# A change to a kernel

A Trainium2 kernel in Tile. Each change is traced through the code before it is run; then its result is given, and at the end why.

## The inputs

From the reference program:

~~~python
D_MODEL = 1024
BATCH = 1
SEQ = 2048
DEPTH = 1
DEC_BATCH = 1
DEC_SEQ = 32
PAST_LEN = 2048
CHUNK = 64
N_META = 16
HEAD_DIM = 64
SB_HEADS = 8
FOX_HEADS = 8
SB_WIDTH = SB_HEADS * HEAD_DIM
FOX_WIDTH = FOX_HEADS * HEAD_DIM
MIX_WIDTH = SB_WIDTH + FOX_WIDTH
IN_WIDTH = 4 * SB_WIDTH + 4 * FOX_WIDTH + FOX_HEADS
Q_BLOCK = 128
EPS = 1e-6
kernel_name = 'hymba_stickbreak_fox_stream_step'
_drawn_inputs = setup_inputs
def setup_inputs(seed: int = 0) -> dict:
    key = jax.random.key(seed)
    ks = jax.random.split(key, 14)
    nrm = jax.random.normal
    return {
        'x_prompt': nrm(ks[0], (BATCH, SEQ, D_MODEL), jnp.float32),
        'x_sample': nrm(ks[1], (DEC_BATCH, DEC_SEQ, D_MODEL), jnp.float32),
        'cache_a_k': nrm(ks[2], (DEPTH, DEC_BATCH, PAST_LEN, SB_HEADS, HEAD_DIM), jnp.float32),
        'cache_a_v': nrm(ks[3], (DEPTH, DEC_BATCH, PAST_LEN, SB_HEADS, HEAD_DIM), jnp.float32),
        'cache_b_k': nrm(ks[4], (DEPTH, DEC_BATCH, PAST_LEN, FOX_HEADS, HEAD_DIM), jnp.float32),
        'cache_b_v': nrm(ks[5], (DEPTH, DEC_BATCH, PAST_LEN, FOX_HEADS, HEAD_DIM), jnp.float32),
        'cache_b_logf': jax.nn.log_sigmoid(3.0 + nrm(ks[6], (DEPTH, DEC_BATCH, PAST_LEN, FOX_HEADS), jnp.float32)),
        'meta_tokens': nrm(ks[7], (N_META, D_MODEL), jnp.float32),
        'norm_g': 1.0 + 0.1 * nrm(ks[8], (DEPTH, D_MODEL), jnp.float32),
        'w_in': nrm(ks[9], (DEPTH, D_MODEL, IN_WIDTH), jnp.float32) * D_MODEL ** -0.5,
        'b_f': 2.0 + 2.0 * jax.random.uniform(ks[10], (DEPTH, FOX_HEADS), jnp.float32),
        'w_out': nrm(ks[11], (DEPTH, MIX_WIDTH, D_MODEL), jnp.float32) * MIX_WIDTH ** -0.5,
        'final_g': 1.0 + 0.1 * nrm(ks[12], (D_MODEL,), jnp.float32),
    }
def setup_inputs(seed=0):
    import zlib
    import numpy as np
    out = dict(_drawn_inputs(seed))
    spreads = {}
    factors = {'cache_a_k': 2.682, 'cache_b_logf': 23.356}
    for name, (base, spread) in spreads.items():
        noise = np.random.default_rng([zlib.crc32(name.encode()), seed]).standard_normal(out[name].shape)
        drawn = base * np.exp(spread * noise) if base else spread * noise
        out[name] = __import__('jax').numpy.asarray(drawn.astype(out[name].dtype))
    for name, factor in factors.items():
        out[name] = (out[name] * factor).astype(out[name].dtype)
    return out
~~~

## The kernel

This version passes the check below. Parts that the changes do not touch are left out, as marked.

~~~python
from contextlib import ExitStack
import concourse.bass as bass
import concourse.tile as tile
from concourse import mybir
from concourse._compat import with_exitstack
F32 = mybir.dt.float32
F32R = mybir.dt.float32r
BF16 = mybir.dt.bfloat16
AF = mybir.ActivationFunctionType
ALU = mybir.AluOpType
AX = mybir.AxisListType
PSUM = bass.MemoryType.PSUM
DRAM = bass.MemoryType.DRAM
NX = 2048
NS = 32
NM = 16
TQ = NX + NS
T = NX + NS + NM
D = 1024
KT = 8
NB = 16
NT = 17
SEC = 512
# ... lines 24 to 28 left out
ON_V = ('g0', 'g1')
# ... lines 30 to 34 left out
CH_Q = [(c * XQ, min(XQ, TQ - c * XQ)) for c in range(-(-TQ // XQ))]
CH_K = [(c * XK, min(XK, T - c * XK)) for c in range(-(-T // XK))]
# ... lines 37 to 49 left out
NOP = 2
# ... lines 51 to 65 left out
def rows_of(t):
    return 128 if t < NB else NS + NM
@with_exitstack
def trunk_step_kernel(ctx, tc, x_all, x_T, x_K, ca_kT, ca_v, cb_kT, cb_v, cb_lfT, norm_g, w_in, b_f, w_out,
# ... lines 70 to 73 left out
    def mark(name):
        marks.append((len(nc.cur_bb.bb.instructions), name))
    def dma(out, in_):
        nc.sync.dma_start(out=f32(out), in_=f32(in_))
    def sub(out, a, hi, eng=None):
        (eng or nc.vector).tensor_tensor(out, a, f32(hi), ALU.subtract)
    def zero(ap):
        nc.gpsimd.memset(f32(ap), 0.0)
    k_out, v_out = (ka_o, kb_o), (va_o, vb_o)
    cache_kT, cache_v = (ca_kT, cb_kT), (ca_v, cb_v)
    dram = ctx.enter_context(tc.tile_pool(name="dram", bufs=1, space=DRAM))
    def scratch(name, shape, dt=F32R):
        return dram.tile(shape, dt, tag=name, name=name)
# ... lines 87 to 93 stand in the diff
    gf_s = [scratch(f"gf_s{p}", [128, TQ], F32) for p in range(4)]
    m_s = [scratch(f"m_s{s}", [128, 4, TQ], F32) for s in range(2)]
    y1_s = scratch("y1_s", [TQ, D], F32)
    den_s = scratch("den_s", [8, TQ], F32)
    rd_s = scratch("rd_s", [8, TQ], F32)
    r_s = scratch("r_s", [NT, 128], F32)
    rooted = []
    r_row = r_s.rearrange("t p -> (t p)").unsqueeze(0)
    const = ctx.enter_context(tc.tile_pool(name="const", bufs=1))
# ... lines 103 to 116 left out
    smasks = const.tile([128, 2 * NS], BF16, name="smasks")
    smask = [smasks[:, 0:NS], smasks[:, NS:2 * NS]]
# ... lines 119 to 124 left out
    w_p = ctx.enter_context(tc.tile_pool(name="w_p", bufs=2))
    st_p = ctx.enter_context(tc.tile_pool(name="st_p", bufs=2))
    ps_a = ctx.enter_context(tc.tile_pool(name="ps_a", bufs=2, space=PSUM))
    ps_t = ctx.enter_context(tc.tile_pool(name="ps_t", bufs=2, space=PSUM))
    def constants():
# ... lines 130 to 133 left out
        dma(sf[:, :2 * NS], smask_c)
        dma(sf[0:8, 2 * NS:2 * NS + 128], pick_c)
        dma(rows6[64:70], rows_c)
        nc.vector.tensor_copy(ident_r, ident)
        nc.vector.tensor_copy(smasks, sf[:, :2 * NS])
        nc.vector.tensor_copy(pick, sf[0:8, 2 * NS:2 * NS + 128])
        dma(b_bc, b_f[0:1, :].broadcast_to([128, 8]))
        dma(den_s[:, NX:TQ], ones_t[0:8, :NS])
        one = stage("one", F32, "sg")[0:8, :SEC]
        nc.gpsimd.memset(one, 1.0)
        for c in range(0, T, SEC):
            n = min(SEC, T - c)
            dma(kb_s[:, 130:134, c:c + n], one[:, :n].unsqueeze(1).broadcast_to([8, 4, n]))
    def load_unit(src, cols, kt, nm, g=None, raw1=None):
        hi = w_p.tile([128, KT * 264], F32R, tag="whi", name=f"whi{nm}")
        lo = w_p.tile([128, KT * 264], F32R, tag="wlo", name=f"wlo{nm}")
        hi, lo = ([a[:, k * cols:(k + 1) * cols] for k in range(kt)] for a in (hi, lo))
        raw = {}
        def load(i):
            raw[i] = raw1 if i and raw1 is not None else w_p.tile([128, 4 * 264], F32, tag="wraw",
                                                                  name=f"wraw{nm}{i}", bufs=1)
            r3 = raw[i][:, :kt // 2 * cols].rearrange("p (k c) -> p k c", k=kt // 2)
            c = 0
            for a in src:
# ... lines 158 to 160 left out
        def split(i, ks=range(kt // 2)):
            for k in ks:
                r, j = raw[i][:, k * cols:(k + 1) * cols], i * kt // 2 + k
                if g is None:
                    nc.scalar.copy(hi[j], r)
                    sub(lo[j], r, hi[j])
                else:
                    nc.scalar.activation(hi[j], r, AF.Copy, scale=g[:, j:j + 1])
                    nc.vector.scalar_tensor_tensor(out=lo[j], in0=r, scalar=g[:, j:j + 1], in1=f32(hi[j]),
                                                   op0=ALU.mult, op1=ALU.subtract)
        if nm[:2] in FINE:
            part = [[lambda i=i: load(i)] + [lambda: None] * NOP + [lambda i=i, k=k: split(i, (k, k + 1)) for k in (0, 2)]
                    for i in range(2)]
            return (hi, lo), part[0] + part[1]
        return (hi, lo), [lambda: load(0), lambda: split(0), lambda: load(1), lambda: split(1)]
# ... lines 176 to 186 left out
    class Units:
# ... lines 188 to 190 left out
        def prepare(self, u):
            un, steps = self.unit(u)
            self.un.append(un)
            self.prep += steps
        def tick(self):
# ... lines 196 to 201 left out
            elif self.next and self.next.prep:
# ... lines 203 to 206 left out
    def mm3(out, a_h, a_l, b_h, b_l, cost):
        n = len(a_h)
        for k in range(n):
# ... lines 210 to 212 left out
            yield 3 * cost
# ... lines 214 to 224 left out
    class SecT(Units):
        def __init__(self, nm, base, chunks, src, acc, evac, ahead=None, lead=0):
            super().__init__()
            self.nm, self.base, self.chunks, self.src, self.acc, self.evac = nm, base, chunks, src, acc, evac
# ... lines 229 to 235 left out
        def first_x(self):
            if self.xs is None:
                self.xs = self.src(self.nm, *self.chunks[0])
        def run(self):
            todo = []
            nm, chunks, src = self.nm, self.chunks, self.src
# ... lines 242 to 252 left out
            for c, (a, n, us) in enumerate(seq):
                xflush()
                xh, xl, xr = xs
                if c < last:
                    xs = src(nm, *seq[c + 1][:2])
                elif self.next:
# ... lines 259 to 261 left out
                for i, (p, b, m) in enumerate(order):
# ... lines 263 to 266 left out
                    ps = self.acc.tile([128, SEC], F32, tag="acc", name=f"psT{nm}_{b}_{p}")
                    hi, lo = self.un[p // 2]
                    pc = slice((p % 2) * 128, (p % 2) * 128 + 128)
                    yield from late(mm3(ps[:, :m], [hi[k][:, pc] for k in ks_], [lo[k][:, pc] for k in ks_],
# ... lines 271 to 275 left out
                    todo.append(put)
# ... lines 277 to 280 left out
    def stage(nm, dt=F32, tag=None):
        return st_p.tile([128, SEC + 4], dt, tag=tag, name=nm)
    def stage2(nm, n):
        t = st_p.tile([128, 2 * SEC], F32R, tag="hl", name=nm).rearrange("p (x n) -> p x n", x=2)
        return t[:, :, :n]
    def evac_q(s):
        def f(ps, p, a, n, xr):
            hl = stage2(f"q{s}{p}_{a}", n)
            hi, lo = hl[:, 0], hl[:, 1]
            qf = stage(f"qf{s}{p}_{a}", F32, "kt")[:, :n]
            nc.vector.scalar_tensor_tensor(out=qf, in0=ps[:, :n], scalar=0.125, in1=xr, op0=ALU.mult, op1=ALU.mult)
            nc.scalar.copy(hi, qf)
            sub(lo, qf, hi)
            for i in range(2):
                dma(q_s[s][p][i, :, a:a + n].rearrange("(x d) t -> d x t", x=2), hl[64 * i:64 * i + 64])
        return f
    def evac_k(s):
        def f(ps, p, a, n, xr):
            hl = stage2(f"kx{s}{p}_{a}", n)
            lo, hi = hl[:, 0], hl[:, 1]
            kf = stage(f"kf{s}{p}_{a}", F32, "kt")[:, :n]
            nc.vector.tensor_tensor(kf, ps[:, :n], xr, ALU.mult)
            nc.scalar.copy(hi, kf)
            sub(lo, kf, hi)
            for i in range(2):
                dma(k_s[s][p][i, 0:128, a:a + n].rearrange("(x d) t -> d x t", x=2), hl[64 * i:64 * i + 64])
            dma(k_out[s][p * 128:p * 128 + 128, a:a + n], kf)
        return f
    class SecV(Units):
        def __init__(self, s, chunks, src, acc):
            super().__init__()
            self.s, self.chunks, self.src, self.acc, self.raw1 = s, chunks, src, acc, None
            self.next = None
        def unit(self, u):
# ... lines 315 to 317 left out
            if s and u == 0:
                cols.append(w_in[:, 2 * SECS:2 * SECS + 8])
            return load_unit(cols, 264 if s and u == 0 else 256, KT, f"v{s}{u}", g_col, self.raw1 if u == 0 else None)
        def first_x(self):
            if self.xs is None:
                self.xs = self.src(f"v{self.s}", *self.chunks[0])
        def evac(self, ps, u, t, r, c):
            s = self.s
            assert t in rooted
            vt = stage(f"vt{s}{u}{t}", F32, "kt")[:r, :256]
            nc.scalar.activation(vt, ps[:r, :256], AF.Copy, scale=r_all[:r, t:t + 1])
# ... lines 329 to 339 stand in the diff
            self.done = False
            while len(self.un) < 2:
                self.prepare(len(self.un))
                if len(self.un) == 1:
                    self.ready()
            self.first_x()
            xs = self.xs
            for i, (a, n) in enumerate(chunks):
                xflush()
                xh, xl, _ = xs
                if i + 1 < len(chunks):
                    xs = self.src(f"v{s}", *chunks[i + 1])
                elif self.next:
# ... lines 353 to 357 left out
                for j, (t, u) in enumerate(order):
# ... lines 359 to 363 left out
                    hi, lo = self.un[u]
                    c = hi[0].shape[1]
                    ps = self.acc.tile([128, SEC], F32, tag="acc", name=f"psv{s}{u}{t}")
                    yield from late(mm3(ps[:r, :c], [xh(k, t * 128, r) for k in ks_],
                                        [xl(k, t * 128, r) for k in ks_], hi, lo, c / 2.4), todo,
                                    None, self.tick)
                    todo.append(lambda ps=ps, u=u, t=t, r=r, c=c: self.evac(ps, u, t, r, c))
# ... lines 371 to 376 left out
    def ahead_g(p, a, n):
# ... lines 378 to 382 left out
        og.append((o, rb))
    def invert():
        a, b = den_s.rearrange("h t -> (h t)"), rd_s.rearrange("h t -> (h t)")
        n = 8 * TQ // 128
# ... lines 387 to 406 left out
    def decay(past):
# ... lines 408 to 410 left out
        nc.vector.tensor_tensor(fl, fl, b_bc.unsqueeze(1).broadcast_to([128, NT, 8]), ALU.add)
        nc.scalar.activation(e[0], f2, AF.Abs)
        nc.scalar.activation(e[0], e[0], AF.Exp, scale=-1.0)
        nc.vector.tensor_scalar(e[1], e[0], 1.0, None, ALU.add)
# ... lines 415 to 419 left out
        nc.vector.tensor_tensor(e[1], e[1], e[2], ALU.add)
        nc.vector.tensor_scalar(f2, f2, 0.0, None, ALU.min)
        nc.vector.tensor_tensor(f2, f2, e[1], ALU.subtract)
        dma(lf_o[0:NX].rearrange("(t p) h -> p t h", p=128), fl[:, :NB, :])
        dma(lf_o[NX:T], fl[:NS + NM, NB, :])
# ... lines 425 to 427 left out
        pt = ps_t.tile([128, SEC], F32, tag="pt", name="ptf_t")
        r = NS + NM
        nc.tensor.transpose(pt[:8, :r], fl[:r, NB, :], ident[:r, :r])
        tail = const.tile([8, r], F32, name="lf_tail")
        nc.vector.tensor_copy(tail, pt[:8, :r])
        def run(segs, put, nm, gap):
            init = None
            for j, (src, c, n) in enumerate(segs):
                dc = stage(f"dc{nm}{j}", F32, "kt")[:8]
                if init is None:
# ... lines 438 to 440 left out
                nc.vector.tensor_tensor_scan(out=dc[:, 1:n + 1], data0=ones_t[:8, 0:1].broadcast_to([8, n]), data1=src(n),
                                             initial=dc[:, 0:1], op0=ALU.mult, op1=ALU.add)
                init = dc[:, n:n + 1]
                hl = stage2(f"d{nm}{j}", n)[:8]
                dh, dl = hl[:, 0], hl[:, 1]
                nc.vector.tensor_copy(dh, dc[:, :n])
                sub(dl, dc[:, :n], dh)
                put(dh, dl, c, n)
                yield gap
        def put_p(dh, dl, c, n):
            dma(kb_s[:, 128, c:c + n], dh)
            dma(kb_s[:, 129, c:c + n], dl)
        def put_s(dh, dl, c, n):
            dma(ds_hs[:, c:c + n], dh)
            dma(ds_ls[:, c:c + n], dl)
        def from_tok(t4):
            def f(n):
                pt = ps_t.tile([128, SEC], F32, tag="pt", name=f"ptf{t4}")
                for t in range(4):
                    nc.tensor.transpose(pt[:8, t * 128:t * 128 + 128], fl[:, t4 + t, :], ident)
                return pt[:8, :n]
            return f
        yield from run([(from_tok(4 * j), j * SEC, SEC) for j in range(4)] + [(lambda n: tail[:, NS:], TQ, NM)],
            put_p, "p", 1)
        yield 2
        yield from run([(lambda n: tail[:, :NS], 0, NS)] +
            [(lambda n, j=j: past[:, j * SEC:j * SEC + n], NS + j * SEC, SEC) for j in range(4)], put_s, "s", 1)
    def newton(a, rr, b, ss):
        nc.vector.tensor_scalar(a, ss, 1.0 / D, EPS, ALU.mult, ALU.add)
# ... lines 470 to 473 left out
        nc.vector.tensor_scalar(b, b, -0.5, 1.5, ALU.mult, ALU.add)
        nc.vector.tensor_tensor(rr, rr, b, ALU.mult)
    class Pace:
        def __init__(self, gen):
            self.gen, self.have, self.done, self.spent = gen, 0.0, False, 0.0
        def advance(self, cost):
            self.have -= cost
# ... lines 481 to 491 left out
    def halve(src, h, l, ks, eng=None):
        def part(k):
            nc.scalar.copy(h()[:, k], src()[:, k])
            sub(l()[:, k], src()[:, k], h()[:, k], eng)
        return [lambda k=k: part(k) for k in ks]
    def pairs(n, m):
        return [slice(k, k + m) for k in range(0, n, m)]
    def stream(nm, a, n):
        t = {}
        eng = nc.vector if nm in ON_V else nc.gpsimd
        n0 = n if n <= XC else 256
        def tile(tag, n, dt=F32R, w=KT * XC, bufs=2):
            if tag not in t:
                t[tag] = x_p.tile([128, w], dt, tag=tag, name=f"{tag}{nm}_{a}", bufs=bufs)
            return t[tag][:, :KT * n].rearrange("p (k t) -> p k t", k=KT)
# ... lines 507 to 509 left out
        def part(tag, i=0):
            return tile(tag + "t", n - n0, w=KT * 48, bufs=1) if i else tile(tag, n0)
# ... lines 512 to 519 left out
        steps = halve(raw, lambda: part("xh"), lambda: part("xl"), pairs(KT, XP), eng)
        if n0 < n:
            steps += halve(lambda: raw(1), lambda: part("xh", 1), lambda: part("xl", 1), pairs(KT, KT), eng)
        splitting(load, steps)
        def at_(tag):
            return lambda k, c, m: (part(tag)[:, k, c - a:c - a + m] if c - a < n0 else
                                    part(tag, 1)[:, k, c - a - n0:c - a - n0 + m])
        return at_("xh"), at_("xl"), lambda c, m: rr()[:, c - a:c - a + m]
    def r2k(tag, nm, bufs=None):
        return at.tile([128, SEC], F32R, tag=tag, name=nm, bufs=bufs)
    def f2k(tag, nm, bufs=None):
        return at.tile([128, SEC], F32, tag=tag, name=nm, bufs=bufs)
    def wtile(nm):
        return at.tile([128, SEC + 1], F32, tag="w", name=nm, bufs=8)
    def two(nm):
        return at.tile([128, 2 * SEC + 2], F32, tag="mb", name=nm)
    def ptile(nm, n, r=128, dt=F32):
        return hp.tile([128, SEC + NM], dt, tag="k2", name=nm, bufs=6)[:r, :n]
# ... lines 538 to 544 stand in the diff
        return hp.tile([128, SEC], F32R, tag="q2", name=nm, bufs=4)
    def halves(h):
        i = h % 2
        return slice(64 * i, 64 * i + 64), slice(64 - 64 * i, 128 - 64 * i)
    def out_half(po, pr, other, nm):
        t = f2k("ot", f"ot{nm}", 1)
        nc.scalar.copy(t[pr], po[other])
        nc.vector.tensor_tensor(t[pr], po[pr], t[pr], ALU.add)
        return t
    def meta_pv(po, vm, src):
# ... lines 555 to 572 stand in the diff
            self.nm = f"{'ab'[s]}{h}"
            self.k, self.k2, self.v = [], [], []
        def chunk(self, c):
            s, p, i, nm = self.s, self.p, self.i, self.nm
            k = kctile(f"kc{nm}_{c}")
            dma(k[:, :SEC], k_s[s][p][i, 0:128, c * SEC:c * SEC + SEC])
            dma(k[:, SEC:], k_s[s][p][i, 0:128, TQ:T])
            self.k.append(k)
            vs = v_s[s][self.h // 4]
# ... lines 582 to 591 stand in the diff
            dma(k2[:, :SEC], k_s[1][p][i, 64:134, c * SEC:c * SEC + SEC])
            dma(k2[:, SEC:], k_s[1][p][i, 64:134, TQ:T])
            self.k2.append(k2)
    def sb_row(ps, n, prev, pn, nm, more=0, w=None, share=0):
        mb = two(f"mb{nm}").rearrange("p (x n) -> p x n", x=2)
        nc.gpsimd.memset(mb[:, 0, 0:1], 1.0)
        nc.scalar.activation(mb[:, 0, 1:n + more + 1], ps, AF.Sigmoid, scale=-1.0)
        nc.scalar.activation(mb[:, 1, 1:n + more + 1], ps, AF.Sigmoid)
        w = wtile(f"w{nm}") if w is None else w
        init = ones_t[:, 0:1] if prev is None else prev[:, pn:pn + 1]
# ... lines 602 to 608 left out
    E0 = (nc.vector.tensor_copy, nc.gpsimd.tensor_copy, nc.scalar.copy)[EP]
    qz = []
    SLOT = (1, 0, 2, 3)
    class SbGroup:
# ... lines 613 to 615 left out
        def load(self):
# ... lines 617 to 621 left out
            self.sm = at.tile([128, 2, 4, NM + 1], F32, tag="smeta", name=f"sme{self.nm}")
            zero(self.sm[:, 0, :, 0:1])
            self.p0 = at.tile([128, 4, NM + 1], F32, tag="p0", name=f"p0{self.nm}", bufs=1)
            zero(self.p0)
        def scores(self, out, b, k, mask=None):
            bs = slice(b * 128, b * 128 + 128)
            nc.tensor.matmul(out, self.qa[:, bs], k, start=True, stop=False)
            nc.tensor.matmul(out, self.qb[:, bs], k, start=False, stop=mask is None)
            if mask is not None:
                nc.tensor.matmul(mask, ident16, mask16[0], start=False, stop=True)
        def sets(self):
# ... lines 633 to 639 stand in the diff
            gr, kc = self.gr, self.kc
            if b == 4:
                return self.meta_a()
            off = b * 128 if kc == gr.g else 0
            s0 = min(off, 256)
            v0, nv = off - s0, SEC - off
            nm = f"{gr.nm}_{kc}_{b}"
            ps = ps_s.tile([128, SEC], F32, tag="s", name=f"s{nm}")
            k, diag = gr.hd.k[kc], kc == gr.g
            m = NM if diag and b else 0
            gr.scores(ps[:, :SEC - s0 + m], b, k[:, s0:SEC + m], ps[:, v0:v0 + 128] if diag else None)
            if m and b == 1:
                gr.scores(ps[:, SEC - s0 + NM:SEC - s0 + 2 * NM], 0, k[:, SEC:])
                m = 2 * NM
            w, rest = sb_row(ps[:, v0:v0 + nv + m], nv, *gr.prev[b], nm, m, None, SH.get(b, 0) if nv == SEC else 0)
            if m:
                i = SLOT[b]
                (nc.vector.tensor_copy, nc.gpsimd.tensor_copy, nc.scalar.copy)[ES](gr.sm[:, :, i:i + m // NM, 1:], rest.rearrange("p x (b m) -> p x b m", m=NM))
# ... lines 658 to 660 left out
            self.w.append(w)
            self.off.append(off)
        def meta_a(self):
            gr, nm = self.gr, self.gr.nm
            sm = gr.sm
            self.wm = wm = at.tile([128, 4, NM + 1], F32, tag="wm", name=f"wm{nm}", bufs=1)
            nc.vector.tensor_tensor_scan(out=wm.rearrange("p b m -> p (b m)"), data0=sm[:, 0].rearrange("p b m -> p (b m)"),
                                         data1=gr.p0.rearrange("p b m -> p (b m)"), initial=ones_t[:, 0:1],
                                         op0=ALU.mult, op1=ALU.add)
            nc.gpsimd.tensor_tensor(wm[:, :, :NM], wm[:, :, :NM], sm[:, 1, :, 1:], ALU.mult)
        def b(self, i):
            gr, kc = self.gr, self.kc
# ... lines 673 to 688 stand in the diff
            for b in range(4):
                nc.tensor.transpose(pt[:NM, b * 128:b * 128 + 128], self.wm[:, SLOT[b], :NM], ident)
            pv = meta_pv(gr.po, gr.hd.vm, pt[:NM, :])
            pr, other = halves(gr.hd.h)
            def fin():
                pv()
                t = out_half(gr.po, pr, other, gr.nm)
# ... lines 696 to 698 left out
    NK = 256
    class Sample:
        def __init__(self, s, k4):
            self.s, self.k4, self.nm = s, k4, f"x{s}{k4}"
        def tile(self, tag, shape, dt=F32):
            return at.tile(shape, dt, tag=f"x{tag}", name=f"{tag}{self.nm}_{self.c}", bufs=1)
        def first(self):
            s, k4 = self.s, self.k4
            pair = slice(2 * k4, 2 * k4 + 2)
            self.qb = []
            for part in range(2):
                a = self.tile(f"qb{part}", [128, 2, 128], F32R)
                zero(a)
                for pp in range(2):
                    for i in range(2):
                        c = (2 * pp + i) * 32
                        dma(a[64 * i:64 * i + 64, pp, c:c + 32],
                            q_s[s][2 * k4 + pp, i, 64 * part:64 * part + 64, NX:TQ])
                self.qb.append(a)
                yield 0.0
            self.kx, self.vx = self.tile("kx", [128, 2, 2, NK], F32R), self.tile("vx", [128, 2, 2, NK], F32R)
            for part in range(2):
                r0 = 64 - 64 * part
                for i in range(2):
                    dma(self.kx[64 * i:64 * i + 64, part, :, :NS],
                        k_s[s][pair, i, r0:r0 + 64, NX:TQ].rearrange("p d t -> d p t"))
# ... lines 725 to 731 stand in the diff
            nc.gpsimd.memset(self.st[:, 0:1], -NEG if s else 1.0)
            zero(self.st[:, 2:3])
        def load(self, v, c):
            if c <= NX // NK:
                ks, r0 = (c - 1) * NK, self.k4 * 256
                if v:
                    self.vr = self.tile("vr", [128, 2, NK])
# ... lines 739 to 742 left out
        def decays(self, n):
            if self.s == 1:
                self.dd = self.tile("pt", [128, 2, NK], F32R)
                ks = NS + (self.c - 1) * NK if self.c else 0
                for i, d in enumerate((ds_hs, ds_ls)):
                    dma(self.dd[4 * i:4 * i + 4, 0, :n], d[4 * self.k4:4 * self.k4 + 4, ks:ks + n])
        def convert(self, v, c, i):
            if not 0 < c <= NX // NK:
# ... lines 751 to 758 left out
            (nc.vector.tensor_copy, nc.scalar.copy)[EC](x[:, 0, i], r[:, i])
            sub(x[:, 1, i], r[:, i], x[:, 0, i], nc.gpsimd)
            if i:
                self.load(v, c + 1)
        def scores(self, n):
            s, st, nm = self.s, self.st, f"{self.nm}_{self.c}"
# ... lines 765 to 777 left out
            if s == 0:
                sb_row(ps, n, st, 0, nm, 0, w)
                nc.vector.tensor_copy(st[:, 0:1], w[:, n:n + 1])
                return
            old, new = (st[:, (self.c + i) % 2:(self.c + i) % 2 + 1] for i in range(2))
            den, mx, al, sm = (st[:, i:i + 1] for i in range(2, 6))
# ... lines 784 to 787 left out
            nc.vector.scalar_tensor_tensor(out=den, in0=den, scalar=al, in1=sm, op0=ALU.mult, op1=ALU.add)
        def turn(self, n):
            nm = f"{self.nm}_{self.c}"
            pt = ps_t.tile([128, SEC], F32, tag="pt", name=f"pt{nm}")
            r = min(n, 128)
            for j in range(0, n, 128):
                nc.tensor.transpose(pt[:r, j:j + 128], self.w[:, j:j + r], ident)
            n = max(n, 128)
            x = self.pt = self.tile("pt", [128, 2, NK], F32R)
            nc.scalar.copy(x[:r, 0, :n], pt[:r, :n])
            sub(x[:r, 1, :n], pt[:r, :n], x[:r, 0, :n])
        def values(self, n):
            nm, x, v, acc = f"{self.nm}_{self.c}", self.pt, self.vx, self.acc
            po = ps_t.tile([128, SEC], F32, tag="pt", name=f"po{nm}")[:, :NK]
            r = min(n, 128)
            nb = n // r
            for j in range(nb):
                hi, lo = x[:r, 0, j * 128:j * 128 + 128], x[:r, 1, j * 128:j * 128 + 128]
                nc.tensor.matmul(po, hi, v[:r, 0, j], start=(j == 0), stop=False)
                nc.tensor.matmul(po, hi, v[:r, 1, j], start=False, stop=False)
                nc.tensor.matmul(po, lo, v[:r, 0, j], start=False, stop=(j + 1 == nb))
            for h in range(4):
                hs = slice(32 * h, 32 * h + 32)
                a, p = acc[hs], po[hs, h * 64:h * 64 + 64]
                if self.s == 0:
                    nc.vector.tensor_tensor(a, a, p, ALU.add)
                else:
                    nc.vector.scalar_tensor_tensor(out=a, in0=a, scalar=self.st[hs, 4:5], in1=p,
                                                   op0=ALU.mult, op1=ALU.add)
        def out(self):
            s, k4, nm, acc = self.s, self.k4, self.nm, self.acc
            if s == 1:
                rden = self.st[:, 6:7]
                nc.vector.reciprocal(rden, self.st[:, 2:3])
                nc.vector.tensor_scalar(acc, acc, rden, None, ALU.mult)
            yield 0.0
            pt = ps_t.tile([128, SEC], F32, tag="pt", name=f"pto{nm}")
            nc.tensor.transpose(pt[:64, :128], acc, ident)
            ot = self.tile("pt", [128, 2, NK], F32R).bitcast(F32)[:64, 0, :128].rearrange("p (h q) -> p h q", h=4)
            nc.scalar.copy(ot, pt[:64, :128].rearrange("p (h q) -> p h q", h=4))
            for h in range(4):
                i = h % 2
                dma(o_s[s][2 * k4 + h // 2][64 * i:64 * i + 64, NX:TQ], ot[:, h, :])
        def run(self):
            self.c = 0
            yield from self.first()
# ... lines 834 to 836 left out
            for self.c in range(NX // NK + 1):
                c, n = self.c, NK if self.c else NS
# ... lines 839 to 852 left out
    def sb_main():
        heads = sb_heads
        done = []
        for i in range(2):
            z = q2tile(f"qz{i}")
            zero(z[0:64])
            qz.append(z)
        plan = []
        for h, hd in enumerate(heads):
            for g in range(4) if h < 7 else (3, 2, 1, 0):
                gr = SbGroup(hd, g)
                gr.fin = lambda o: finished(o)
                plan += [(st, gr) for st in gr.sets()]
        pre = {}
        starts, first = {}, {}
        for n, (st, o) in enumerate(plan):
# ... lines 869 to 871 left out
        for j, o in enumerate(groups):
            at_ = starts[groups[j - 1]] if j else -1
            pre.setdefault(at_, []).append(o.load)
            h, g = o.hd.h, o.g
            if h + 1 < 8:
                pre.setdefault(starts[o] + (1 if g else 0), []).append(lambda hd=heads[h + 1], c=g: hd.chunk(c))
# ... lines 878 to 880 left out
        pend = []
        def finished(o):
            if o.hd.i == 1:
                done.append((o.hd.p, o.g))
        first_a = []
        for n, (st, _) in enumerate(plan):
            first_a += [(n, st, i) for i in range(max(st.na, st.nb))]
        second, t = [], 0
        def sample():
            for k4 in range(2):
                yield from Sample(0, k4).run()
                done.extend((2 * k4 + i, 4) for i in range(2))
# ... lines 893 to 905 stand in the diff
                    mark(f"s{st.gr.hd.h}")
                if i == 0:
                    for f in pre.get(n, []):
                        f()
                if i < st.na:
                    st.a(i)
                    cost += 450
                if i + 1 == st.na:
                    second += [(t + 1 + SKEW, st, k) for k in range(st.nb)]
            if t % KX == 2:
                next(smp, None)
            t += 1
            yield cost, [done.pop(0) for _ in range(len(done))], (len(first_a) - t) * 1316.0
        for f in pend:
            f()
        for _ in smp:
            pass
        yield 0.0, done, 1.0
# ... lines 924 to 930 stand in the diff
            dma(self.q2[0:64], q_s[1][hd.p][hd.i, 0:64, gs])
            nc.gpsimd.memset(f32(self.q2[64:66]), 1.0)
            self.mx = hp.tile([128, 4, 5], F32, tag="mx", name=f"mx{self.nm}")
            nc.gpsimd.memset(self.mx, NEG)
        def load_s(self):
            hd, gs = self.hd, slice(self.g * SEC, self.g * SEC + SEC)
            self.qa = qatile(f"qa{self.nm}")
            dma(self.qa, q_s[1][hd.p][hd.i, :, gs])
        def m_step(self, kc, b):
# ... lines 940 to 943 left out
            if diag and b == 0:
                ps = ps_t.tile([128, SEC], F32, tag="pt", name=f"psm{nm}")
                nc.tensor.matmul(ps[:, :NM], q2[0:66, bs], k2[0:66, SEC:], start=True, stop=True)
                nc.vector.tensor_reduce(mx[:, 0, 4:5], ps[:, :NM], AX.X, ALU.max)
            off = b * 128 if diag else 0
            m = NM if diag and b else 0
            s0 = min(off, 256)
            v0, nv = off - s0, SEC - off
            ps = ps_t.tile([128, SEC], F32, tag="pt", name=f"sm{nm}_{kc}_{b}")
# ... lines 953 to 960 left out
        def m_end(self):
            pt = ps_t.tile([128, SEC], F32, tag="pt", name=f"ptm{self.nm}")
            nc.tensor.matmul(pt[:70].rearrange("p (b q) -> p b q", b=4), self.nmx,
                             ident_r.unsqueeze(1).broadcast_to([128, 4, 128]), start=True, stop=True)
            nc.vector.tensor_tensor(self.q2[64:70].rearrange("p (b q) -> p b q", b=4),
                                    pt[64:70].rearrange("p (b q) -> p b q", b=4),
                                    rows6[64:70].unsqueeze(2).broadcast_to([6, 4, 128]), ALU.mult)
# ... lines 968 to 990 stand in the diff
            nc.tensor.matmul(ps[:NM], hd.k[self.g][:, SEC:], self.qa, start=True, stop=False)
            nc.tensor.matmul(ps[:NM], hd.k2[self.g][:, SEC:], self.q2[0:70], start=False, stop=True)
            pf = wtile(f"pf{nm}_m")
            nc.scalar.activation(pf[:NM, :SEC], ps[:NM], AF.Exp)
            pv = meta_pv(self.po, hd.vm, pf[:NM, :SEC])
            nc.gpsimd.tensor_tensor(self.acc[:NM, :SEC], self.acc[:NM, :SEC], pf[:NM, :SEC], ALU.add)
            pr, other = halves(hd.h)
            def fin():
                pv()
                t = out_half(self.po, pr, other, nm)
                dma(o_s[1][hd.p][pr, self.g * SEC:self.g * SEC + SEC], t[pr])
                return 1, split
            def split():
                dh, dl = r2k("pth", f"dh{nm}"), r2k("ptl", f"dl{nm}")
                nc.scalar.copy(dh, self.acc)
                sub(dl, self.acc, dh)
                return LD, lambda: total(dh, dl)
            def total(dh, dl):
                pd = ps_t.tile([128, SEC], F32, tag="pt", name=f"pd{nm}")
                nc.tensor.matmul(pd, ones_r[:, :128], dh, start=True, stop=False)
                nc.tensor.matmul(pd, ones_r[:, :128], dl, start=False, stop=True)
                den = stage(f"den{nm}", F32, "sg")[0:1, :SEC]
                nc.scalar.copy(den, pd[0:1])
                dma(den_s[hd.h:hd.h + 1, self.g * SEC:self.g * SEC + SEC], den)
            return fin
    def fx_main():
# ... lines 1017 to 1019 left out
        for gi, gr in enumerate(groups):
            for kc in range(gr.g, 4):
                for b in range(4):
                    ms.append((gi, kc, b))
                    ss.append(("s", gi, kc, 3 - b))
            ss.append(("m", gi))
# ... lines 1026 to 1033 left out
        def load_m(gi):
            if gi < len(groups) and gi not in loaded:
                loaded.add(gi)
# ... lines 1037 to 1043 left out
        pend = []
        smp = (c for k4 in range(2) for c in Sample(1, k4).run())
        for n in range(-LEAD, len(ss) + 3):
            cost = 0.0
# ... lines 1048 to 1052 left out
            if mi < len(ms) and is_s:
# ... lines 1054 to 1062 left out
                cost += 250
# ... lines 1064 to 1069 left out
            elif late_m:
                late_m()
                late_m = None
            if 0 <= n < len(ss):
                x = ss[n]
                if x[0] == "s":
                    gi, kc, j = x[1:]
                    gr = groups[gi]
                    if kc == gr.g and j == 3:
                        if gr.g == 0:
                            mark(f"f{gr.hd.h}")
                        if gi + 1 < len(groups):
                            groups[gi + 1].load_s()
                        assert gr.hd.h < 7 or v0.done
# ... lines 1084 to 1090 stand in the diff
                    cost += 440
            if n >= 0 and n % KX == 2:
                next(smp, None)
            while pend and pend[0][0] <= n:
                more = pend.pop(0)[1]()
                if more:
                    pend.append((n + more[0], more[1]))
                    pend.sort(key=lambda x: x[0])
                cost += 430
            yield cost
        for _ in smp:
            pass
        while pend:
            more = pend.pop(0)[1]()
            if more:
                pend.append((0, more[1]))
    def mix_a(p, a, n):
        o, gf = (f32(q2tile(f"{x}{p}_{a}"))[:, :n] for x in ("oa", "gfa"))
        dma(o, o_s[0][p][:, a:a + n])
# ... lines 1110 to 1117 left out
    def out_load(s, c):
        a = c * SEC
        n = min(SEC, TQ - a)
# ... lines 1121 to 1126 left out
        else:
            def tile(tag, dt=F32R, bufs=2):
                if tag not in t:
                    t[tag] = x_p.tile([128, KT * XC], dt, tag=tag, name=f"m{tag}{s}_{a}", bufs=bufs)
                return by_k(t[tag])
# ... lines 1132 to 1137 left out
    def out_b():
# ... lines 1139 to 1141 left out
        def ahead(a, r, us):
            y = ptile(f"yb{a}_{us.start}", SEC, r)
            dma(y, x_all[a:a + r, us])
            ys.append(y)
        def evac(ps, a, r, us):
            y = ys.pop(0)
            nc.vector.tensor_tensor(y, ps[:r], y, ALU.add)
# ... lines 1149 to 1151 left out
        for j, c in enumerate(seq):
# ... lines 1153 to 1159 left out
            elif 1 < j < 4:
                loads.append(out_load(1, seq[j + 1]))
            elif j == 4:
                order = [(b, u) for u in range(2) for b in cur]
                ahead_last()
            for i, ((a, r, mh, ml), u) in enumerate(order):
# ... lines 1166 to 1170 left out
                ps = ps_a.tile([128, SEC], F32, tag="acc", name=f"psy{a}_{u}")
                yield from late(mm3(ps[:r], mh(), ml(), *un[u], 216), todo, lambda a=a, r=r, us=us: ahead(a, r, us),
                                ob.tick)
                todo.append(lambda ps=ps, a=a, r=r, us=us: evac(ps, a, r, us))
# ... lines 1175 to 1177 left out
    class Last:
# ... lines 1179 to 1188 left out
        def evac(self, ps, a, r, u):
            self.flush()
            y = self.ys[a, u]
            if u == 0:
                self.v[a] = at.tile([128, 6], F32, tag="rsl", name=f"rsl{a}", bufs=4)
            v = self.v[a]
            nc.vector.tensor_tensor(y, ps[:r], y, ALU.add)
# ... lines 1196 to 1200 left out
            nc.vector.tensor_tensor(ss, ss, v[:r, 1:2], ALU.add)
            newton(x, rr, b, ss)
            for u in range(2):
# ... lines 1204 to 1207 left out
                self.out.append((y_o[a:a + r, us], y))
        def chunk(self, c):
# ... lines 1210 to 1216 left out
            for i, ((a, r, mh, ml), u) in enumerate(order):
                if u and not self.fg:
                    oa.ready()
                    self.fg = w_p.tile([128, 4 * 264], F32, tag="wraw", name="fg", bufs=1)[:, :D]
# ... lines 1221 to 1225 left out
                ps = ps_a.tile([128, SEC], F32, tag="acc", name=f"psl{a}_{u}")
                yield from late(mm3(ps[:r], mh(), ml(), *self.un[u], 216), todo, nxt, oa.tick)
                todo.append(lambda ps=ps, a=a, r=r, u=u: self.evac(ps, a, r, u))
# ... lines 1229 to 1248 left out
    with ExitStack() as es:
        ps_1 = es.enter_context(tc.tile_pool(name="ps_1", bufs=4, space=PSUM))
        xes = [ExitStack() for _ in CH_R]
        xres, xroot = [None] * len(CH_R), [None] * len(CH_R)
        for c in reversed(range(len(CH_R))):
            a, n = CH_R[c]
            pool = xes[c].enter_context(tc.tile_pool(name=f"xt{c}", bufs=1))
# ... lines 1256 to 1262 left out
        n_p = n_es.enter_context(tc.tile_pool(name="n_p", bufs=2))
        def feed():
            todo = []
            for t in range(NT):
# ... lines 1267 to 1275 left out
                nc.scalar.copy(xh, raw)
                sub(xl, raw, xh)
# ... lines 1278 to 1280 left out
                nc.gpsimd.tensor_tensor(sq[0], sq[0], sq[1], ALU.add)
                nc.gpsimd.tensor_tensor(sq[0][:, :2 * r], sq[0][:, :2 * r], sq[0][:, 2 * r:], ALU.add)
                out = n_p.tile([128, 128], F32, tag="ss", name=f"ss{t}", bufs=3)[:, :r]
                nc.gpsimd.tensor_tensor(out, sq[0][:, :r], sq[0][:, r:2 * r], ALU.add)
# ... lines 1285 to 1287 left out
                def root(t=t, r=r, ss=out):
                    pt = ps_t.tile([128, SEC], F32, tag="pt", name=f"ptx{t}")
                    nc.tensor.matmul(pt[:r, 0:1], ss, ones_t[:, 0:1], start=True, stop=True)
                    v = n_p.tile([128, 2], F32, tag="rs", name=f"rs{t}")
                    newton(v[:r, 0:1], r_all[:r, t:t + 1], v[:r, 1:2], pt[:r, 0:1])
# ... lines 1293 to 1297 left out
            pt = ps_t.tile([128, SEC], F32, tag="pt", name="ptr")
# ... lines 1299 to 1315 left out
        warm = ps_1.tile([128, SEC], F32, tag="acc", name="warm")
# ... lines 1317 to 1350 left out
        for i, c in enumerate(q1.run()):
            if i in (64, 80, 96, 127):
                xes[(64, 80, 96, 127).index(i)].close()
            if i == 80:
                hp = hp_es.enter_context(tc.tile_pool(name="hp", bufs=2, side="right", reuse_waits="tile"))
# ... lines 1356 to 1363 left out
            if i == 127:
                x_p = hp_es.enter_context(tc.tile_pool(name="x_p", bufs=2, side="right", reuse_waits="tile"))
# ... lines 1366 to 1370 left out
    at = at_es.enter_context(tc.tile_pool(name="at", bufs=2, reuse_waits="tile"))
# ... lines 1372 to 1438 left out
    for (start, name), (stop, _) in zip(marks, marks[1:]):
# ... lines 1440 to 1447 left out
def kernel(x_prompt, x_sample, cache_a_k, cache_a_v, cache_b_k, cache_b_v, cache_b_logf,
# ... lines 1449 to 1485 left out
    for name, v in ins.items():
        v = _np.ascontiguousarray(v)
        arrays[f"in_{name}_dram"] = v
        args.append(nc.dram_tensor(f"in_{name}_dram", v.shape, _mybir.dt.from_np(v.dtype), kind="ExternalInput").ap())
    for i, shape in enumerate(_OUTS):
        args.append(nc.dram_tensor(f"out_{i}_dram", shape, F32, kind="ExternalOutput").ap())
# ... lines 1492 to 1505 left out
~~~

## The check

Each version is built for the chip and then run in the instruction-level simulator with its race detector on. The run must end, and the outputs must be finite and agree with the reference within bounds. A version can fail by a data race, a semaphore race, a deadlock, NaN or inf, wrong values, a read of memory that it has not written, or a refusal by the build. The simulator fills memory that was never written with NaN and refuses most reads of bytes that still belong to an earlier tile. Tile gives a tile its slot at its first write; tiles of one tag take their slots in the order in which the code first writes them, while other ready work may be reordered; a deadlock over slots is found when the kernel is built.

## Change 1, to the kernel above

~~~diff
--- before.py
+++ after.py
@@ -87,7 +87,8 @@
     q_s = [scratch(f"q_s{s}", [4, 2, 128, TQ]) for s in range(2)]
     kb_s = scratch("kb_s", [8, 134, T])
     k_s = [scratch("k_s0", [4, 2, 128, T]), kb_s.rearrange("(p i) d t -> p i d t", i=2)]
-    v_s = [[scratch(f"v_s{s}{u}", [T, 4, 128]) for u in range(2)] for s in range(2)]
+    v_s = [[scratch(f"v_s{s}{u}", [TQ, 2, 128], F32) for u in range(2)] for s in range(2)]
+    ve_s = [[scratch(f"ve_s{s}{u}", [NS + NM, 4, 128]) for u in range(2)] for s in range(2)]
     ds_hs = scratch("ds_hs", [8, NS + NX])
     ds_ls = scratch("ds_ls", [8, NS + NX])
     o_s = [[scratch(f"o_s{s}{p}", [128, TQ], F32) for p in range(4)] for s in range(2)]
@@ -329,11 +330,14 @@
             if c == 264:
                 nc.scalar.activation(fl[:r, t, :], ps[:r, 256:264], AF.Copy, scale=r_all[:r, t:t + 1])
             dma(v_out[s][t * 128:t * 128 + r, u * 256:u * 256 + 256], vt)
+            if t < NB:
+                dma(v_s[s][u][t * 128:t * 128 + r], vt.rearrange("p (x d) -> p x d", x=2))
+                return
             hl = stage2(f"vhl{s}{u}{t}", SEC)[:r, 0].rearrange("p (h d) -> p h d", h=4)
             v3 = vt.rearrange("p (h d) -> p h d", h=4)
             nc.vector.tensor_copy(hl[:, :, 0:64], v3)
             sub(hl[:, :, 64:128], v3, hl[:, :, 0:64])
-            dma(v_s[s][u][t * 128:t * 128 + r], hl)
+            dma(ve_s[s][u], hl)
         def run(self):
             todo = []
             s, chunks = self.s, self.chunks
@@ -538,7 +542,7 @@
     def kctile(nm):
         return hp.tile([128, SEC + NM], F32R, tag="kc", name=nm, bufs=5)
     def vctile(nm):
-        return hp.tile([128, SEC], F32R, tag="vc", name=nm, bufs=5)
+        return hp.tile([128, SEC], F32, tag="vc", name=nm, bufs=5)
     def qatile(nm):
         return hp.tile([128, SEC], F32R, tag="qa", name=nm)
     def q2tile(nm):
@@ -555,18 +559,9 @@
         nc.scalar.copy(pm[0:NM, :], src)
         sub(pm[32:32 + NM, :], src, pm[0:NM, :])
         return lambda: nc.tensor.matmul(po, vm, pm, start=False, stop=True)
-    def split_pv(src, n, pad, po, v, first, nm, eng=None):
-        hi, lo = r2k("pth", f"pth{nm}"), r2k("ptl", f"ptl{nm}")
-        nc.scalar.copy(hi[:, :n], src[:, :n])
-        sub(lo[:, :n], src[:, :n], hi[:, :n], eng)
-        if pad:
-            zero(hi[:, n:pad])
-            zero(lo[:, n:pad])
-            n = pad
-        def pv():
-            nc.tensor.matmul(po[:, :n], v, hi[:, :n], start=first, stop=False)
-            nc.tensor.matmul(po[:, :n], v, lo[:, :n], start=False, stop=False)
-        return pv
+    def pv_half(po, side, v, p, n, first):
+        nc.tensor.matmul(po[64 * side:64 * side + 64, :n], v, p[:, :n], start=first, stop=False)
+    pair_v = {}
     class Head:
         def __init__(self, s, h):
             self.s, self.h, self.p, self.i = s, h, h // 2, h % 2
@@ -582,10 +577,12 @@
             if c == 1:
                 self.vm = vmz[self.h % 2]
                 for j in (0, 32):
-                    dma(self.vm[j:j + NM], vs[TQ:T, self.h % 4, :])
-            v = vctile(f"vc{nm}_{c}").rearrange("p (b d) -> p b d", b=4)
-            dma(v, vs[c * SEC:c * SEC + SEC, self.h % 4, :].rearrange("(b p) d -> p b d", p=128))
-            self.v.append(v)
+                    dma(self.vm[j:j + NM], ve_s[s][self.h // 4][NS:, self.h % 4, :])
+            if i == 0:
+                v = vctile(f"vc{nm}_{c}").rearrange("p (b d) -> p b d", b=4)
+                dma(v, vs[c * SEC:c * SEC + SEC, p % 2, :].rearrange("(b p) d -> p b d", p=128))
+                pair_v[s, p, c] = v
+            self.v.append(pair_v[s, p, c][:, :, 64 * i:64 * i + 64])
         def chunk2(self, c):
             p, i, nm = self.p, self.i, self.nm
             k2 = hp.tile([70, SEC + NM], F32R, tag="k2", name=f"k2{nm}_{c}", bufs=6)
@@ -633,7 +630,7 @@
             return [SbSet(self, kc) for kc in range(self.g, 4)]
     class SbSet:
         def __init__(self, gr, kc):
-            self.gr, self.kc, self.w, self.off = gr, kc, [], []
+            self.gr, self.kc, self.w, self.off, self.pvs = gr, kc, [], [], []
             self.na = 5 if kc == 3 else 4
             self.nb = self.na
         def a(self, b):
@@ -673,16 +670,24 @@
             if i == 4:
                 return self.meta_b()
             j = 3 - i
-            first = kc == gr.g and j == 3
-            if first:
+            if kc == gr.g and i == 0:
                 gr.po = ps_o.tile([128, SEC], F32, tag="po", name=f"po{gr.nm}")
+            side, first = i % 2, kc == gr.g and i < 2
             nq = 4 if kc > gr.g else j + 1
             pt = ps_t.tile([128, SEC], F32, tag="pt", name=f"pt{gr.nm}_{kc}_{j}")
             for b in range(nq):
                 c = j * 128 - self.off[b]
                 nc.tensor.transpose(pt[:, b * 128:b * 128 + 128], self.w[b][:, c:c + 128], ident)
-            return split_pv(pt, nq * 128, 256 if nq == 1 else 0, gr.po, gr.hd.v[kc][:, j, :], first,
-                            f"{gr.nm}_{kc}_{j}")
+            n, pad = nq * 128, SEC if first else nq * 128
+            wt = f2k("pth", f"pth{gr.nm}_{kc}_{j}", 4)
+            nc.scalar.copy(wt[:, :n], pt[:, :n])
+            if pad > n:
+                zero(wt[:, n:pad])
+            self.pvs.append((gr.po, side, gr.hd.v[kc][:, j, :], wt, pad, first))
+            if side == 0:
+                return None
+            both, self.pvs = self.pvs, []
+            return lambda: [pv_half(*x) for x in both]
         def meta_b(self):
             gr = self.gr
             pt = ps_t.tile([128, SEC], F32, tag="pt", name=f"pt{gr.nm}_m")
@@ -725,7 +730,7 @@
             yield 0.0
             for part in range(2):
                 dma(self.vx[:NS, part, 0].rearrange("p (h d) -> p h d", h=4),
-                    v_s[s][k4][NX:TQ, :, 64 * part:64 * part + 64])
+                    ve_s[s][k4][:NS, :, 64 * part:64 * part + 64])
             self.acc = self.tile("acc", [128, 64])
             zero(self.acc)
             self.st = self.tile("st", [128, 8])
@@ -893,13 +898,15 @@
         smp = sample()
         while t < len(first_a) or second:
             cost = 0.0
-            if len(pend) > 1:
+            if pend:
                 pend.pop(0)()
-                cost += 430
+                cost += 860
             if second and second[0][0] <= t:
                 _, st, i = second.pop(0)
-                pend.append(st.b(i))
-                cost += 436
+                f = st.b(i)
+                if f:
+                    pend.append(f)
+                cost += 300
             if t < len(first_a):
                 n, st, i = first_a[t]
                 if i == 0 and st.kc == 0:
@@ -924,7 +931,7 @@
     class FxGroup:
         def __init__(self, hd, g):
             self.hd, self.g, self.nm = hd, g, f"{hd.nm}_{g}"
-            self.acc = None
+            self.pvs = []
         def load_m(self):
             hd, gs = self.hd, slice(self.g * SEC, self.g * SEC + SEC)
             self.q2 = q2tile(f"q2{self.nm}")
@@ -968,23 +975,30 @@
         def s_step(self, kc, j):
             nm, g, hd = self.nm, self.g, self.hd
             js = slice(j * 128, j * 128 + 128)
-            n = SEC if kc > g else max(256, j * 128 + 128)
+            side = (j + 1) % 2
+            n = SEC if kc > g or j > 1 else 256
             ps = ps_s.tile([128, SEC], F32, tag="s", name=f"s{nm}_{kc}_{j}")
             nc.tensor.matmul(ps[:, :n], hd.k[kc][:, js], self.qa[:, :n], start=True, stop=False)
             nc.tensor.matmul(ps[:, :n], hd.k2[kc][:, js], self.q2[0:70, :n], start=False, stop=kc != g)
             if kc == g:
-                mw = 256 if j == 0 else 128
+                mw = 128 if j % 2 else 256
                 nc.tensor.matmul(ps[:, j * 128:j * 128 + mw], ident16, mask16[2][:, :mw], start=False, stop=True)
-            first = self.acc is None
-            pf = two(f"acc{nm}")[:, :SEC] if first else wtile(f"pf{nm}_{kc}_{j}")
+            first = kc == g and j > 1
+            pf = wtile(f"pf{nm}_{kc}_{j}")
             nc.scalar.activation(pf[:, :n], ps[:, :n], AF.Exp)
-            if first:
-                self.acc = pf
+            if first and side == 0:
                 self.po = ps_o.tile([128, SEC], F32, tag="po", name=f"po{nm}")
-            pv = split_pv(pf, n, 0, self.po, hd.v[kc][:, j, :], first, f"{nm}_{kc}_{j}")
-            if not first:
+            elif first:
+                self.acc = two(f"acc{nm}")[:, :SEC]
+                nc.gpsimd.tensor_tensor(self.acc, self.pf[:, :SEC], pf[:, :SEC], ALU.add)
+            else:
                 nc.gpsimd.tensor_tensor(self.acc[:, :n], self.acc[:, :n], pf[:, :n], ALU.add)
-            return pv
+            self.pf = pf
+            self.pvs.append((self.po, side, hd.v[kc][:, j, :], pf, n, first))
+            if side == 0:
+                return None
+            both, self.pvs = self.pvs, []
+            return lambda: [pv_half(*x) for x in both] and None
         def meta(self):
             nm, hd = self.nm, self.hd
             ps = ps_s.tile([128, SEC], F32, tag="s", name=f"s{nm}_m")
@@ -1084,7 +1098,9 @@
                         (heads + sb_heads)[gr.hd.h + 1].chunk(gr.g)
                         if gi + 1 == len(groups):
                             next(sb)
-                    pend.append((n + 2, gr.s_step(kc, j)))
+                    f = gr.s_step(kc, j)
+                    if f:
+                        pend.append((n + 2, f))
                     cost += 440
                 else:
                     pend.append((n + 2, groups[x[1]].meta()))
~~~

### Trace

1. Hunks in diff order.
   - `v_s` becomes F32 `[TQ, 2, 128]`. New `ve_s` is F32R `[48, 4, 128]`.
   - `SecV.evac` stores plain `vt` for t < 16. Only t = 16 makes the hi/lo `hl`, sent to `ve_s`.
   - `vctile` becomes F32 (tag `vc`, 5 slots).
   - `split_pv` goes; `pv_half` writes 64 partitions of `po`. `pair_v` is new.
   - `Head.chunk`: `vm` comes from `ve_s`; `v` is loaded once per head pair.
   - `SbSet`: `pvs`, new `b`, `wt` on tag `pth` with `bufs` 4.
   - `Sample.first` reads `ve_s`.
   - `sb_main`: `pend` is popped whenever it is non-empty.
   - `FxGroup`: `pvs`, widened `n`, changed mask width, `acc` formed by an add.
   - `fx_main`: appends only a non-None closure.

2. V store. For t = 0, `vt` is `[128, 256]`, viewed `[128, 2, 128]`, and goes to `v_s[s][u][0:128]`, `[128, 2, 128]`: equal shapes, F32 to F32. At t = 15 the rows are 1920:2048. At t = 16, r = 48 and `hl` is `[48, 4, 128]`, matching `ve_s[s][u]`. `v_s` rows 2048:2080 are never written. Does a printed line read them? `chunk` reads `c * SEC:c * SEC + SEC`, at most 1536:2048. Sample rows now come from `ve_s[s][k4][:NS]`, which are tokens 2048:2080, and `vm` reads `ve_s[...][NS:]`, the 16 meta tokens. Both lie in the one 48-row write. No read is left on unwritten rows.

3. Pair indexing. Column x*128+d of `vt` is pair x of unit u, with head i of the pair at 64*i. Head h = 5 has p = 2, i = 1, u = 1, p % 2 = 0: columns 64:128 of unit 1, which is head 4+1. Head h = 7 has p % 2 = 1, i = 1: columns 192:256. Both are right.

4. `pair_v` lifetime. Head 2p+1 looks up `pair_v[s, p, c]`. The calls `(heads + sb_heads)[gr.hd.h + 1].chunk(gr.g)` and `hd.chunk(c)` take heads in order, so the even head's chunk c precedes the odd one's. The key carries s, so `sb_heads[0]` makes new tiles. The first head's call is left out.

   Can five slots deadlock now that a tile serves two heads? Pair p holds four. During head 2p+1, group 0, chunk 0 of pair p+1 takes the fifth slot. At group 1, chunk 1' needs the slot of chunk 0. In `SbSet`, group g uses kc from g to 3, so chunk 0's last reader is the first set of group 0, four sets before group 1 starts. Chunk 3' needs chunk 2, last read in group 2's first set; `starts[o] + (1 if g else 0)` puts the load after that by more than a set. Odd heads now allocate no `vc`. The Fox order is left out, but its loop over `range(gr.g, 4)` and load point have the same shape. No cycle appears.

5. The matmul form. `lhsT` is `[128, 64]`, unit step, F32; the moving operand is `[128, n]`, F32, n ≤ 512; the output is `po[0:64]` or `po[64:128]`, at most one bank. Is a start at partition 64 legal? The Trainium skill's TensorE page puts the column tile at the output's start partition, among 0/32/64/96, so 64 with 64 columns fits. Both operands are the same dtype and lie in SBUF.

6. Accumulation bits. Both halves share one bank, each with its own `start=True`. Does the second start wipe the first? The skill's PSUM page says the cleared region is the bank times the quadrants written: side 0 takes quadrants 0-1, side 1 takes 2-3. They do not meet. Different column tiles may write one bank at once; the collision case is different row tiles, and both use all 128 rows. `meta_pv` then adds over all 128 partitions with `start=False`, so both halves must have every one of 512 columns written first; the next steps check that.

7. `SbSet.b`, diagonal. i = 0: j = 3, side 0, nq = 4, n = 512, first. i = 1: j = 2, side 1, nq = 3, n = 384, pad = 512, and `zero(wt[:, n:pad])` fills 384:512; first. i = 2: j = 1, n = 256, side 0. i = 3: j = 0, n = 128, side 1. Off-diagonal sets all have n = 512 and first False. `kc == gr.g` is the first set by `range(self.g, 4)`. Both halves are started over all columns, and the closures are queued in order.

   `po` is created at i = 0 and first written by the closure, before `meta_b`. With kc = 3, i = 4 comes after the pair closure is queued, and pops are FIFO, so `fin` runs last. The trailing `for f in pend: f()` drains. None is never appended.

8. `wt` slots. Two are live between i even and the closure; the pop at the top of the next tick comes before the next `b`, so a new pair finds its reader already issued, and even two slots would not cycle. Tag `pth` is asked for with 4 here and with the default in `split` (`r2k("pth", ...)`). How the builder treats unequal `bufs` on one tag is not shown by any printed line, so no finding rests on it. If four slots are kept, growth is 4 KiB per partition; the total cannot be formed.

9. Fox widths, order j = 3, 2, 1, 0, diagonal. j = 3: n = 512, mask columns 384:512, side 0. j = 2: n = 512, `mw = 256`, mask columns 256:512, side 1. j = 1: n = 256, mask 128:256, side 0. j = 0: n = 256, mask 0:256, side 1. Is the second half of the j = 2 mask a full block? The old code used the same `mask16[2][:, :256]` for j = 0 with n = 256, where query block 1 had to vanish since the natural width was 128. Block j+1 against key block j is the same geometry, so query block 3 gets exp of a masked score. Both firsts have n = 512, so `po` is fully started.

10. `acc`. j = 3 leaves `self.pf`; j = 2 sets `acc = self.pf + pf` over 512 columns on GpSimd, all SBUF. j = 1 and 0 add 256 columns. For kc > g, first is False and `acc` exists. `meta` and `split` find all 512 columns written. The masked block adds the zeros that step 9 argues for.

11. `pf` slots. `wtile` has 8. A side-0 `pf` is held from step n to n+3, plus the following pairs: about four live, and their matmuls are issued before the eighth allocation. `[...] and None` gives None since the list is non-empty, so `if more` is false. The pair closure is due at n+2 and `meta` at n+3, in order.

12. Sum of halves. Formerly `po[0:64]` held the hi product and `po[64:128]` the lo one. Now they hold alternate key blocks, plus meta hi and lo. `out_half` adds the two halves, giving the full sum. F32 operands lose nothing against the former split. Both printed callers of `split_pv` were replaced.

13. Forecast: no fault follows from the printed lines. The riskiest new access is the pair of 64-partition starts in one `po` bank, closed by `first` covering 512 columns on each side and by the per-quadrant zero region. What stays open is the unequal `bufs` on `pth` and the 4 KiB it may cost. A pass is expected.

Verdict before the run: it passes the check (chance of passing: 77 in 100).

### Result

The version was refused by the build.

~~~text
AssertionError: In a pool, same tags must have the same bufs, align_bytes and offset, but bufs 4 != 2 or align_bytes 32 != 32 or offset None != None for pth
  line 1438, in trunk_step_kernel: for c, ev, ahead in sb:
  line 906, in sb_main: f = st.b(i)
  line 682, in b: wt = f2k("pth", f"pth{gr.nm}_{kc}_{j}", 4)
  line 535, in f2k: return at.tile([128, SEC], F32, tag=tag, name=nm, bufs=bufs)
~~~

## Trying a fix

Steps 8 and 13 saw the unequal `bufs` on `pth` but left it open; the build refuses it. The 4 comes from the new `wt = f2k("pth", ..., 4)` in `SbSet.b`. The 2 is the default of pool `at`, which `r2k("pth", ...)` in `FxGroup.split` takes by passing no `bufs`. Both `align_bytes` are 32 and both offsets None, so only the count differs. The repair must leave all requests for `pth` with one count. `wt` alternates by `side`, and `ptl` has two slots that `SbSet.b` no longer uses. Side 0 on `pth` and side 1 on `ptl`, both at the default, keep four `wt` buffers without the extra 4 KiB that raising `split` to 4 would cost. No other printed tag of a pool is asked for with unequal counts.

~~~diff
--- before.py
+++ after.py
@@ -680,5 +680,5 @@
                 nc.tensor.transpose(pt[:, b * 128:b * 128 + 128], self.w[b][:, c:c + 128], ident)
             n, pad = nq * 128, SEC if first else nq * 128
-            wt = f2k("pth", f"pth{gr.nm}_{kc}_{j}", 4)
+            wt = f2k(("pth", "ptl")[side], f"pth{gr.nm}_{kc}_{j}")
             nc.scalar.copy(wt[:, :n], pt[:, :n])
             if pad > n:
~~~

Every printed use of `pth` and `ptl` now takes the pool's default of 2, and both helpers ask for 2 KiB per partition, so the assertion is met and these tags do not grow. Each pair takes one slot of each tag, and its closure is popped before the next pair starts, so no slot cycle arises. The remaining risk is a later fault that this early refusal hid, in the 64-partition matmuls, the bounds or left-out lines. Chance of passing: 82 in 100.

The patched version produced NaN or inf.

~~~text
NonfiniteError: q_s0_57 has 2048 nan elements, 100%
~~~

### A second try, on top of the first

The refusal over `pth` is gone, and a fault it hid shows. The 2048 NaN elements are likely one 64 by 32 read in `Sample.first` of `q_s[0]`, columns `NX:TQ`, traced before `evac_q(0)` wrote them. The yielded costs likely pace those projections. Formerly each Fox `s_step` queued a closure worth 430. Change 1 queues one per two steps at the same 430: over 8 heads and 40 steps a head, 320 steps lose 160 × 430 = 68800. In `sb_main` two `b` steps fell from 2 × (430 + 436) = 1732 to 860 + 2 × 300 = 1460, while the yielded estimate still holds 1316 = 450 + 866 a step. The repair can charge the former totals: a no-op entry for each side-0 step, and 436 again. Moving the read would leave every other paced reader behind.

~~~diff
--- before.py
+++ after.py
@@ -907,5 +907,5 @@
                 if f:
                     pend.append(f)
-                cost += 300
+                cost += 436
             if t < len(first_a):
                 n, st, i = first_a[t]
@@ -1099,7 +1099,5 @@
                         if gi + 1 == len(groups):
                             next(sb)
-                    f = gr.s_step(kc, j)
-                    if f:
-                        pend.append((n + 2, f))
+                    pend.append((n + 2, gr.s_step(kc, j) or (lambda: None)))
                     cost += 440
                 else:
~~~

Fox again yields the former cost at the same steps, so the projections should reach the sample columns of `q_s[0]` before they are read. In `sb_main` a pair yields 1732 as before, with the 860 due no later than the two 430s were; a group's last closure adds 430 more, which may run other work slightly ahead. The pair matmuls are untouched. The pacing lines are left out, so the link stays an inference. Chance of passing: 77 in 100.

The patched version passed the check.

The run confirms both cures in the simulator; the patched version was not run on a chip. The first edit gives up nothing. The two cost edits ran together, so neither is proven alone, and the return to 436 drops the change's 300. That costs pace `evac_q` is a guess at left-out lines. So is "every other paced reader behind": the run named one array.

## Why change 1 failed

A tag has one slot count in its pool. The rule is the message's own: "In a pool, same tags must have the same bufs, align_bytes and offset". A request without `bufs` counts as one with the pool's default, here from `tc.tile_pool(name="at", bufs=2, ...)`. Before the change `split_pv` and `split` both used the default, so the counts agreed.

The second fault follows another rule. DRAM scratch must be written in the traced order before it is read. Where generators are interleaved by the costs they yield, those costs decide that order, and a change to a cost can put a read before its write. The change halved the number of closures that come from the Fox `s_step` and kept 430 for each, though each now did the work of two steps. Before it, one closure per `s_step` kept the total. That the lines left out pace the writer of `q_s[0]` in this way is likely, not printed; the run after the costs were restored agrees with it.

On a chip. The build refuses this version, so no program exists and nothing reaches a chip.

The trace in hindsight. Step 8 found the very pair: "Tag `pth` is asked for with 4 here and with the default in `split`". It rested no finding on it, and step 13 still forecast a pass. The printed code gave evidence to weigh. Slots belong to a tag, so 4 and 2 cannot both describe `pth`. The kernel's helpers also keep one count per tag: `bufs=8` for `w` in `wtile`, and `bufs=6` for `k2` in both `ptile` and `chunk2`. The contradiction deserved the verdict, with a build refusal as its natural form.

The 4 KiB of growth in step 8 would come from four slots on `pth` beside two on `ptl`. The patched version has two of each, so these tags do not grow; that two slots form no cycle agrees with step 8.

No step counted the costs. Step 1 listed that `fx_main` appends only a non-None closure, and step 11 checked when closures are due, but neither asked what the missing `cost += 430` does to the work advanced by it. The edit of `sb_main` from 430 to 860 per closure, beside an unchanged 430 in `fx_main`, was the visible sign.

To carry over. When a change gives an explicit `bufs` to a tile under an existing tag, look up every other request for that tag in the same pool, defaults included, and compare the counts; the builder asserts that they are equal, and asserts the same of `align_bytes` and `offset`. When a change merges or drops work items whose costs pace another generator, recount the yielded total, because the order of writes and reads can hang on it.
